# A change to a kernel

A Trainium2 kernel in Tile. Each change is traced through the code before it is run; then its result is given, and at the end why.

## The reference

~~~python
import jax, jax.numpy as jnp
from jax import lax
import numpy as np
D_MODEL = 1024
BATCH = 1
SEQ = 1024
DEPTH = 2
N_MIXERS = 2
N_ATTN_LAYERS = (DEPTH + 1) // 2
N_POOL_LAYERS = DEPTH // 2
GRID_W = 64
EPS = 1e-6
HEAD_DIM = 64
N_HEADS = D_MODEL // HEAD_DIM
N_KV_HEADS = 4
GQA_GROUP = N_HEADS // N_KV_HEADS
Q_BLOCK = 128
ROPE_THETA = 10000.0
ROPE_PAIRS = HEAD_DIM // 4
QKV_DIM = (N_HEADS + 2 * N_KV_HEADS) * HEAD_DIM
POOL_WINDOWS = (2, 4, 8, 16)
N_POOL_GROUPS = len(POOL_WINDOWS)
POOL_GROUP_W = D_MODEL // N_POOL_GROUPS
MEM_LEN = 256
X_HEADS = 4
X_HEAD_DIM = D_MODEL // X_HEADS
D_FF = 2816
CONV_W = 3
kernel_name = "hybrid_axial_gqa_pool_encoder"
def rmsnorm(x, gain):
    x32 = x.astype(jnp.float32)
    y = x32 * lax.rsqrt(jnp.mean(x32 * x32, axis=-1, keepdims=True) + EPS)
    return (y * gain.astype(jnp.float32)).astype(x.dtype)
def axial_rope_tables(seq_len):
    n_rows = seq_len // GRID_W
    row = jnp.repeat(jnp.arange(n_rows, dtype=jnp.float32), GRID_W)
    col = jnp.tile(jnp.arange(GRID_W, dtype=jnp.float32), n_rows)
    inv_freq = ROPE_THETA ** (-jnp.arange(ROPE_PAIRS, dtype=jnp.float32) / ROPE_PAIRS)
    ang = jnp.stack([row[:, None] * inv_freq, col[:, None] * inv_freq], axis=1)
    return jnp.cos(ang), jnp.sin(ang)
def apply_axial_rope(x, cos, sin):
    b, s, h, d = x.shape
    xs = x.astype(jnp.float32).reshape(b, s, h, 2, 2, ROPE_PAIRS)
    x1, x2 = xs[..., 0, :], xs[..., 1, :]
    c = cos[None, :, None]
    sn = sin[None, :, None]
    out = jnp.stack([x1 * c - x2 * sn, x2 * c + x1 * sn], axis=-2)
    return out.reshape(b, s, h, d).astype(x.dtype)
def axial_gqa_attention(h, w_qkv, q_gain, k_gain, w_o):
    b, s, _ = h.shape
    qkv = h @ w_qkv
    q_end = N_HEADS * HEAD_DIM
    k_end = q_end + N_KV_HEADS * HEAD_DIM
    q = qkv[..., :q_end].reshape(b, s, N_HEADS, HEAD_DIM)
    k = qkv[..., q_end:k_end].reshape(b, s, N_KV_HEADS, HEAD_DIM)
    v = qkv[..., k_end:].reshape(b, s, N_KV_HEADS, HEAD_DIM)
    q = rmsnorm(q, q_gain)
    k = rmsnorm(k, k_gain)
    cos, sin = axial_rope_tables(s)
    q = apply_axial_rope(q, cos, sin) * (HEAD_DIM ** -0.5)
    k = apply_axial_rope(k, cos, sin)
    n_blk = s // Q_BLOCK
    qb = q.reshape(b, n_blk, Q_BLOCK, N_KV_HEADS, GQA_GROUP, HEAD_DIM).transpose(1, 0, 3, 4, 2, 5)
    kt = k.transpose(0, 2, 1, 3)
    vt = v.transpose(0, 2, 1, 3)
    def attend_block(q_blk):
        scores = jnp.einsum('bkgqd,bksd->bkgqs', q_blk, kt).astype(jnp.float32)
        p = jax.nn.softmax(scores, axis=-1).astype(vt.dtype)
        return jnp.einsum('bkgqs,bksd->bkgqd', p, vt)
    o = lax.map(attend_block, qb)
    o = o.transpose(1, 0, 4, 2, 3, 5).reshape(b, s, N_HEADS * HEAD_DIM)
    return o @ w_o
def multiscale_pool_mixer(h, w_grp, scale):
    b, s, d = h.shape
    hg = h.astype(jnp.float32).reshape(b, s, N_POOL_GROUPS, POOL_GROUP_W)
    csum = jnp.concatenate(
        [jnp.zeros((b, 1, N_POOL_GROUPS, POOL_GROUP_W), jnp.float32), jnp.cumsum(hg, axis=1)], axis=1)
    t = jnp.arange(s)[:, None]
    win = jnp.array(POOL_WINDOWS, dtype=jnp.int32)[None, :]
    lo = jnp.clip(t - win // 2, 0, s)
    hi = jnp.clip(t + win - win // 2, 0, s)
    s_hi = jnp.take_along_axis(csum, hi[None, :, :, None], axis=1)
    s_lo = jnp.take_along_axis(csum, lo[None, :, :, None], axis=1)
    count = (hi - lo).astype(jnp.float32)[None, :, :, None]
    mixed = (s_hi - s_lo) / count - hg
    y = jnp.einsum('bsgc,gcd->bsgd', mixed, w_grp.astype(jnp.float32)).reshape(b, s, d)
    return (y * scale.astype(jnp.float32)).astype(h.dtype)
def memory_cross_attention(h, mem_n, w_q, w_kv, w_o):
    b, s, _ = h.shape
    m = mem_n.shape[1]
    q = (h @ w_q).reshape(b, s, X_HEADS, X_HEAD_DIM) * (X_HEAD_DIM ** -0.5)
    kv = mem_n @ w_kv
    k = kv[..., :D_MODEL].reshape(b, m, X_HEADS, X_HEAD_DIM)
    v = kv[..., D_MODEL:].reshape(b, m, X_HEADS, X_HEAD_DIM)
    scores = jnp.einsum('bshd,bmhd->bhsm', q, k).astype(jnp.float32)
    p = jax.nn.softmax(scores, axis=-1).astype(v.dtype)
    o = jnp.einsum('bhsm,bmhd->bshd', p, v).reshape(b, s, D_MODEL)
    return o @ w_o
def conv_gated_ffn(h, w_up, conv_w, conv_b, w_down):
    u = h @ w_up
    up = jnp.pad(u, ((0, 0), (1, 1), (0, 0)))
    u = up[:, :-2] * conv_w[0] + up[:, 1:-1] * conv_w[1] + up[:, 2:] * conv_w[2] + conv_b
    gate, val = u[..., :D_FF], u[..., D_FF:]
    return (jax.nn.silu(gate) * val) @ w_down
def setup_inputs(seed: int = 0) -> dict:
    key = jax.random.key(seed)
    ks = jax.random.split(key, 24)
    f32 = jnp.float32
    def nrm(k, shape, scale):
        return jax.random.normal(k, shape, f32) * scale
    def gain(k, shape):
        return 1.0 + 0.05 * jax.random.normal(k, shape, f32)
    na, nb = N_ATTN_LAYERS, N_POOL_LAYERS
    return {
        "x": nrm(ks[0], (BATCH, SEQ, D_MODEL), 1.0),
        "mem": nrm(ks[1], (BATCH, MEM_LEN, D_MODEL), 1.0),
        "attn_norm": gain(ks[2], (na, D_MODEL)),
        "attn_w_qkv": nrm(ks[3], (na, D_MODEL, QKV_DIM), D_MODEL ** -0.5),
        "attn_q_gain": gain(ks[4], (na, HEAD_DIM)),
        "attn_k_gain": gain(ks[5], (na, HEAD_DIM)),
        "attn_w_o": nrm(ks[6], (na, N_HEADS * HEAD_DIM, D_MODEL), (N_HEADS * HEAD_DIM) ** -0.5),
        "pool_norm": gain(ks[7], (nb, D_MODEL)),
        "pool_w": nrm(ks[8], (nb, N_POOL_GROUPS, POOL_GROUP_W, POOL_GROUP_W), POOL_GROUP_W ** -0.5),
        "pool_scale": gain(ks[9], (nb, D_MODEL)),
        "xattn_norm": gain(ks[10], (DEPTH, D_MODEL)),
        "mem_norm": gain(ks[11], (DEPTH, D_MODEL)),
        "xattn_w_q": nrm(ks[12], (DEPTH, D_MODEL, D_MODEL), D_MODEL ** -0.5),
        "xattn_w_kv": nrm(ks[13], (DEPTH, D_MODEL, 2 * D_MODEL), D_MODEL ** -0.5),
        "xattn_w_o": nrm(ks[14], (DEPTH, D_MODEL, D_MODEL), D_MODEL ** -0.5),
        "ffn_norm": gain(ks[15], (DEPTH, D_MODEL)),
        "ffn_w_up": nrm(ks[16], (DEPTH, D_MODEL, 2 * D_FF), D_MODEL ** -0.5),
        "ffn_conv_w": nrm(ks[17], (DEPTH, CONV_W, 2 * D_FF), CONV_W ** -0.5),
        "ffn_conv_b": nrm(ks[18], (DEPTH, 2 * D_FF), 0.02),
        "ffn_w_down": nrm(ks[19], (DEPTH, D_FF, D_MODEL), D_FF ** -0.5),
        "final_norm": gain(ks[20], (D_MODEL,)),
    }
def reference(x, mem, attn_norm, attn_w_qkv, attn_q_gain, attn_k_gain, attn_w_o,
              pool_norm, pool_w, pool_scale,
              xattn_norm, mem_norm, xattn_w_q, xattn_w_kv, xattn_w_o,
              ffn_norm, ffn_w_up, ffn_conv_w, ffn_conv_b, ffn_w_down,
              final_norm):
    ia = 0
    ib = 0
    for i in range(DEPTH):
        if i % N_MIXERS == 0:
            x = x + axial_gqa_attention(rmsnorm(x, attn_norm[ia]), attn_w_qkv[ia],
                                        attn_q_gain[ia], attn_k_gain[ia], attn_w_o[ia])
            ia += 1
        else:
            x = x + multiscale_pool_mixer(rmsnorm(x, pool_norm[ib]), pool_w[ib], pool_scale[ib])
            ib += 1
        x = x + memory_cross_attention(rmsnorm(x, xattn_norm[i]), rmsnorm(mem, mem_norm[i]),
                                       xattn_w_q[i], xattn_w_kv[i], xattn_w_o[i])
        x = x + conv_gated_ffn(rmsnorm(x, ffn_norm[i]), ffn_w_up[i], ffn_conv_w[i],
                               ffn_conv_b[i], ffn_w_down[i])
    return rmsnorm(x, final_norm)
_drawn_inputs = setup_inputs
def setup_inputs(seed=0):
    import zlib
    import numpy as np
    out = dict(_drawn_inputs(seed))
    spreads = {}
    factors = {'attn_norm': 8.0,
     'attn_q_gain': 8.0,
     'attn_k_gain': 8.0,
     'xattn_norm': 7.677,
     'mem_norm': 5.33,
     'ffn_conv_b': 9.59,
     'pool_norm': 3.791,
     'pool_scale': 3.934,
     'ffn_norm': 3.691}
    for name, (base, spread) in spreads.items():
        noise = np.random.default_rng([zlib.crc32(name.encode()), seed]).standard_normal(out[name].shape)
        drawn = base * np.exp(spread * noise) if base else spread * noise
        out[name] = __import__('jax').numpy.asarray(drawn.astype(out[name].dtype))
    for name, factor in factors.items():
        out[name] = (out[name] * factor).astype(out[name].dtype)
    return out
~~~

## The kernel

This version passes the check below. Parts that the changes do not touch are left out, as marked.

~~~python
from contextlib import ExitStack
from functools import partial
import numpy as np
import concourse.bass as bass
import concourse.tile as tile
from concourse import mybir
from concourse.masks import make_identity
F32 = mybir.dt.float32
F32R = mybir.dt.float32r
AF = mybir.ActivationFunctionType
OP = mybir.AluOpType
AX = mybir.AxisListType
P = 128
D = 1024
S = 1024
NT = S // P
NK = D // P
# ... lines 18 to 21 left out
NKV = 4
# ... lines 23 to 25 left out
MEM = 256
XH = 4
XHD = D // XH
FF = 2816
NF = FF // P
PAD = 8
PIECE = P - 2 * PAD
NPIECE = -(-S // PIECE)
LAST = S - (NPIECE - 1) * PIECE
# ... lines 35 to 38 left out
NQ = NF // 2 - 1
# ... lines 40 to 52 left out
    parts = []
    for w in WINDOWS:
        lo, hi = np.clip(t - w // 2, 0, S), np.clip(t + w - w // 2, 0, S)
        inside = (t[:, None] >= lo[None, :]) & (t[:, None] < hi[None, :])
        b = inside / (hi - lo)[None, :].astype(np.float64) - np.eye(S)
        first, last = np.zeros((P, PIECE)), np.zeros((P, LAST))
# ... lines 59 to 61 left out
    return np.ascontiguousarray(np.concatenate(parts, axis=1).astype(np.float32))
def skewed(n, *stages):
    for step in range(n + max(lag for lag, _ in stages)):
        for lag, stage in stages:
            if 0 <= step - lag < n:
                stage(step - lag)
class Slots:
    def __init__(self, tiles):
        self.tiles = tiles
        self.freed = {(i, h): 0 for i in range(len(tiles)) for h in range(2)}
        self.clock = 0
    def whole(self):
        return [i for i in range(len(self.tiles)) if (i, 0) in self.freed and (i, 1) in self.freed]
    def get(self):
        i = min(self.whole(), key=lambda i: max(self.freed[i, 0], self.freed[i, 1]))
        del self.freed[i, 0], self.freed[i, 1]
        return i
    def put(self, *slots):
        self.put_half(*((i, h) for i in slots for h in range(2)))
    def get_half(self):
# ... lines 82 to 87 stand in the diff
            self.freed[h] = self.clock
    def v(self, i, a):
        return self.tiles[i].rearrange("p (a b) -> p a b", a=a)
    def hv(self, h):
        return self.tiles[h[0]][:, h[1] * 1024:(h[1] + 1) * 1024]
# ... lines 93 to 99 stand in the diff
        self.room = {pool: [0.0] * n for pool, n in room.items()}
        self.ops, self.last, self.since, self.users, self.clock = [], {}, {}, {}, 0.0
        self.known, self.pools, self.ended = {}, {}, {}
    def add(self, kind, n, emit, reads=(), writes=(), take=(), uses=(), gives=None, late=None):
# ... lines 104 to 123 left out
    def hold(self, pool, key, ended=lambda: None):
        self.pools[key], self.ended[key] = pool, ended
# ... lines 126 to 136 left out
        uses = {k: len(ops) for k, ops in self.users.items()}
# ... lines 138 to 184 left out
class Seven:
    LO, HI = slice(0, 512), slice(512, 1024)
    def __init__(self, kn, w, columns, X, Xd, gain):
        self.kn, self.nc, self.R = kn, kn.nc, kn.R
        self.w, self.columns, self.X, self.Xd, self.gain = w, columns, X, Xd, gain
        self.H, self.raws, self.place, self.ops, self.bank, self.ps, self.r = {}, {}, {}, {}, {}, {}, {}
# ... lines 191 to 193 left out
    def norm(self, t):
        x = self.X[t]
        self.nc.vector.scalar_tensor_tensor(x, x, self.r.pop(t), self.gain, op0=OP.mult, op1=OP.mult)
    def turn(self, t):
        self.ps[t] = [self.kn.psB() for _ in range(2)]
        for b in range(NK):
            self.nc.tensor.transpose(self.ps[t][b // 4][:, b % 4 * P:(b % 4 + 1) * P],
                                     self.X[t][:, b * P:(b + 1) * P], self.kn.ident)
# ... lines 202 to 208 left out
        lo, hi = self.LO, self.HI
        src = {"T2": self.X[t][:, hi], "T3": self.X[t][:, lo], "T4": self.X[t - 1][:, hi]}[name]
# ... lines 211 to 214 left out
        nc, ps, lo, hi = self.nc, self.ps[t], self.LO, self.HI
# ... lines 216 to 222 left out
        nc, ps, lo, hi = self.nc, self.ps.pop(t), self.LO, self.HI
# ... lines 224 to 234 left out
        x, y, hi = self.X[t - 1], self.X[t], self.HI
        self.sub(e, x[:, hi], x[:, hi], y[:, hi])
    def load(self, f, j):
        c = self.columns(f)[j]
        src = self.w[:, c:c + P].rearrange("(k p) n -> p k n", p=P)
        self.nc.sync.dma_start(out=self.raws[f][j].rearrange("p (k n) -> p k n", k=NK), in_=src)
    def first_load(self, f, n):
        self.raws[f] = [self.kn.scr() for _ in range(n)]
        self.place[f] = [f"raw{f}{j}" for j in range(3)]
# ... lines 244 to 248 left out
    def block(self, f, name):
        j, h = self.AT[name]
        return self.raws[f][j][:, h * 512:(h + 1) * 512]
# ... lines 252 to 256 left out
    def high(self, f, name):
        h = self.ops[f, name] = self.R.get_half()
        self.kn.high(self.halves(h)[0], self.block(f, name))
    def low(self, f, name):
        self.kn.low(*self.halves(self.ops[f, name]), self.block(f, name))
# ... lines 262 to 265 left out
    PRODUCTS = {2: ("A12", "B21", "x", "g", 0), 1: ("A11", "B11", "z", "g", 0), 5: ("S1", "T1", "y", "v", 1),
# ... lines 267 to 269 left out
        R = self.R
        left, right, bank = self.PRODUCTS[n][:3]
# ... lines 272 to 281 left out
    def read(self, f, n, how):
        _, _, bank, name, h = self.PRODUCTS[n]
# ... lines 284 to 287 left out
        if how == "copy":
            self.nc.scalar.copy(out, p)
        else:
            self.nc.vector.tensor_tensor(out=out, in0=p, in1=out, op=OP.add)
# ... lines 292 to 303 stand in the diff
        for i, (n, t) in enumerate(steps):
            gemm(n, t)
            free(n, t)
# ... lines 307 to 319 left out
    def plan_rest(self, plan):
        X = lambda t, h: (f"X{t}", h)
        nc, lo, hi = self.nc, self.LO, self.HI
# ... lines 323 to 327 left out
        def sub(out, p, q, reads, writes, uses=(), late=None):
# ... lines 329 to 331 left out
        ps = lambda g: lambda: self.ps[t][g]
        at = lambda ap, h: lambda: ap[:, h]
        banks = [("turned", g) for g in range(2)]
# ... lines 335 to 351 left out
    def plan_load(self, plan, f, *js):
        for j in js:
            plan.add("load", 1, partial(self.load, f, j), (), [(self.place[f][j], h) for h in range(2)], uses=[self.place[f][j]])
# ... lines 355 to 367 left out
    def plan_product(self, plan, f, n, last):
        left, right, bank, name, h = self.PRODUCTS[n]
# ... lines 370 to 374 left out
        plan.add("product", 12, emit, [op] + [("H", right, t) for t in (1, 3, 5, 7)], [(bank, f)],
                 [("A" if bank == "x" else "B", (bank, f))] if fresh else (), [op] + ([] if fresh else [(bank, f)]),
                 ("half", 4) if last else None)
        u, new = (name, f), n in (2, 5)
        how = "add" if (u, h) in plan.last else "copy"
# ... lines 380 to 385 stand in the diff
        pool = lambda name, **k: ctx.enter_context(tc.tile_pool(name=name, bufs=1, **k))
        self.cst = pool("cst")
# ... lines 388 to 390 left out
        self.R = Slots([self.rp.tile([P, 2048], F32R, name=f"R{i}") for i in range(N_SLOTS)])
        nc = self.nc
        self.ident = self.cst.tile([P, P], F32, name="ident")
        make_identity(nc, self.ident)
        self.WT = {}
        self.mh = self.cst.tile([P, 8], F32, name="mh")
        nc.vector.memset(self.mh, -0.5)
    def psA(self):
        return self.ps.tile([P, 1024], F32, name="pA", bufs=self.banks[0])
    def psB(self):
        return self.ps.tile([P, 512], F32, name="pB", bufs=self.banks[1])
    def psum(self, name, *banks):
        self.banks = banks
        self.ps = self.tc.tile_pool(name=name, bufs=1, space=bass.MemoryType.PSUM, reuse_waits="tile")
        return self.ps
    def scr(self):
        return self.fp.tile([P, 1024], F32, name="scr", bufs=6)
    def stat(self, n, name):
        return self.st.tile([P, n], F32, name=name, bufs=4)
    def high(self, hi, src):
        self.nc.scalar.activation(hi, src, AF.Copy)
    def low(self, hi, lo, src):
        self.nc.vector.tensor_tensor(out=lo, in0=src, in1=hi.bitcast(F32), op=OP.subtract)
    def hi_lo(self, hi, lo, src, scale=None):
# ... lines 415 to 421 left out
    def load_w(self, hi, lo, src, a):
        rv = self.scr().rearrange("p (a b) -> p a b", a=a)
        self.nc.sync.dma_start(out=rv, in_=src)
        self.hi_lo(hi, lo, rv)
    def load_piece(self, w, c0, slots):
        src = w[:, c0:c0 + 256].rearrange("(k p) n -> p k n", p=P)
# ... lines 428 to 430 left out
    def stage_piece(self, w, c0, slots, gs=(0, 1)):
        src = w[:, c0:c0 + 256].rearrange("(k p) n -> p k n", p=P)
        h, l = (self.R_(s).rearrange("p (a b) -> p a b", a=8) for s in slots)
        parts = []
# ... lines 435 to 443 left out
        src = w[:, n * 512:(n + 1) * 512].rearrange("(k p) n -> p k n", p=P)
# ... lines 445 to 463 left out
    def row_rstd(self, x, junk=None):
        ss = self.stat(1, "ss")[:x.shape[0]]
        junk = self.psA() if junk is None else junk
        self.nc.scalar.activation(junk, x, AF.Square, accum_out=ss)
# ... lines 468 to 470 left out
        self.nc.vector.scalar_tensor_tensor(dst, x, r, gain, op0=OP.mult, op1=OP.mult)
# ... lines 472 to 478 left out
    def mm3(self, out, ah, al, bh, bl, start, stop, more=False):
# ... lines 480 to 483 left out
    def put_T(self, slots, t):
        def put(g, p):
            h, l = (self.R.v(s, 4)[:, :, (t % 4) * P:(t % 4 + 1) * P] for s in slots[2 * g:2 * g + 2])
            self.hi_lo(h, l, p)
        return put
# ... lines 489 to 516 stand in the diff
            hs[t] = self.scr()
            self.normed(X[t], gain, hs[t])
# ... lines 519 to 523 left out
    def attention(self):
        nc, R, a, tc = self.nc, self.R, self.a, self.tc
# ... lines 526 to 530 left out
        Q, prs, OT, sums = {}, {}, [], {}
        def scores(u):
            if u in prs:
# ... lines 534 to 540 stand in the diff
                for part in range(2):
                    nc.tensor.matmul(s[:, kh * 512:(kh + 1) * 512], q,
                                     R.v(K[part][kh], 4)[:, kv],
# ... lines 544 to 555 left out
        with tc.tile_pool(name="qk", bufs=1, reuse_waits="tile") as qk, self.psum("psq", 1, 6) as self.ps:
# ... lines 557 to 582 left out
            def lhs(t):
                return lambda k: self.blk(hT[t // 4], k, slice((t % 4) * P, (t % 4 + 1) * P))
# ... lines 585 to 637 left out
            def load(i):
                hs[i] = self.scr()
                nc.sync.dma_start(out=hs[i], in_=xin[i * P:(i + 1) * P, :])
# ... lines 641 to 724 left out
        self.ps = self.ctx.enter_context(self.psum("ps", 2, 4))
        with tc.tile_pool(name="at", bufs=1, reuse_waits="tile") as at:
# ... lines 727 to 733 left out
            def values(u):
# ... lines 735 to 751 left out
                if hh % 2:
                    hi, lo = (R.v(x, 8)[:, hh // 2] for x in OT[j])
# ... lines 754 to 758 left out
            skewed(len(units), (0, scores), (2, turn_p), (3, values))
            R.put(*V, *K[0], *K[1])
        return OT
# ... lines 762 to 802 stand in the diff
        self.load_piece(self.a["xattn_w_q"][i], c * 256, ws)
        return ws
    def cross_q(self, qT, c, half, ws, hT, ms=(0, 1)):
        R = self.R
        wh, wl = (R.v(s, 8) for s in ws)
        if not ms[0]:
            qT[c, half] = R.get()
        qv = R.tiles[qT[c, half]].rearrange("p (m i n) -> p m i n", m=2, i=2)
        for m in ms:
            p = self.psB()
            cols = slice(m * P, (m + 1) * P)
            for k in range(NK):
# ... lines 815 to 823 stand in the diff
            if c:
                ws = self.cross_piece(i, c)
            for half in range(2):
                if (c, half) not in qT:
                    self.cross_q(qT, c, half, ws, hT)
                    ahead()
# ... lines 830 to 851 stand in the diff
            p3 = pr.rearrange("p (h m) -> p h m", h=XH)
            rs = self.stat(4, "sum4")
            for h in range(XH):
                nc.scalar.activation(p3[:, h], s[:, h], AF.Exp, bias=nm[:, h:h + 1], accum_out=rs[:, h:h + 1])
            ri = self.stat(4, "inv4")
# ... lines 857 to 864 stand in the diff
            self.transposed(prs.pop(t), self.put_T(PT[t % 2], t // 2))
        def values(half, ms):
            pt = PT[half]
# ... lines 868 to 870 left out
            for m in ms:
                p = self.psB()
                cols = slice(m * P, (m + 1) * P)
# ... lines 874 to 883 left out
        for t in range(4):
            scores(2 * t + 1)
            turn(2 * t)
        values(0, (0, 1))
        turn(1)
# ... lines 889 to 904 stand in the diff
                return
# ... lines 906 to 918 stand in the diff
        c3 = cw[:2 * NF, :512].rearrange("p (j c) -> p j c", j=4)
        nc.sync.dma_start(out=c3[:, :3], in_=a["ffn_conv_w"][i].rearrange("j (f c) -> f j c", c=P))
        nc.sync.dma_start(out=c3[:, 3], in_=a["ffn_conv_b"][i].rearrange("(f c) -> f c", c=P))
        def turn():
            cp = self.psB()[:, :4 * 2 * NF].rearrange("p (j f) -> p j f", j=4)
            for j in range(4):
                nc.tensor.transpose(cp[:, j, :], c3[:, j, :], self.ident[:2 * NF, :2 * NF])
# ... lines 926 to 950 stand in the diff
        G = self.tc.dram_tile([2 * P, S], F32, name=f"G{i}")
        G7 = self.tc.dram_tile([NQ, P, 7 * 512], F32, name=f"Gs{i}")
        WT = self.WT.pop(i)
        C, fixed, half = {}, {}, U.half
        def taps(name, j):
            def centre(f):
# ... lines 957 to 1000 left out
        PLACE = ("A12", "A22", "S4", "S3", "A11", "S1", "S2")
# ... lines 1002 to 1008 left out
            def add(out, p, q, op, reads, writes, uses=()):
                plan.add("add", 512, lambda: nc.vector.tensor_tensor(out=out(), in0=p(), in1=q(), op=op), reads, writes,
                         uses=uses, late=late)
# ... lines 1012 to 1019 left out
        GA = {}
# ... lines 1021 to 1023 left out
            def fetch():
                GA[raw] = self.scr()
                nc.sync.dma_start(out=GA[raw][:, :w].rearrange("p (q c) -> p q c", c=256),
                                  in_=G7[qs[0]:qs[-1] + 1, :, at:at + 256].rearrange("q p c -> p q c"))
            def high():
                hs = GA[r, g, n] = [R.get_half(), R.get_half()]
                self.high(R.hv(hs[0])[:, :w], GA[raw][:, :w])
            def low():
                h, l = (R.hv(h)[:, :w] for h in GA[r, g, n])
                self.low(h, l, GA.pop(raw)[:, :w])
# ... lines 1034 to 1037 left out
        WD, raws = {}, {}
# ... lines 1039 to 1048 left out
            def high(n, j, h):
                x = WD[q, n] = R.get_half()
                self.high(U.halves(x)[0], raws[q, j][:, h * 512:(h + 1) * 512])
            def low(n, j, h):
                self.low(*U.halves(WD[q, n]), raws[q, j][:, h * 512:(h + 1) * 512])
# ... lines 1054 to 1061 left out
        banks = {}
# ... lines 1063 to 1085 left out
                def back(t=t):
                    X[t] = home[t]
                    nc.sync.dma_start(out=X[t], in_=Xd[t * P:(t + 1) * P, :])
# ... lines 1089 to 1099 left out
        hl, raw = {}, {}
        def plan_operand(plan, kind, f, late):
            o, parts = ("raw", kind, f), [("part", kind, f, j) for j in range(2)]
            def fetch():
                raw[kind, f] = self.scr()
                src = G[(f - 2 * NQ) * P:(f + 1 - 2 * NQ) * P, :] if kind == "g" else wd[f * P:(f + 1) * P, :]
                nc.sync.dma_start(out=raw[kind, f], in_=src)
            def high():
                hs = hl[kind, f] = [R.get_half(), R.get_half()]
                self.high(R.hv(hs[0]), raw[kind, f])
            def low():
                self.low(*(R.hv(h) for h in hl[kind, f]), raw.pop((kind, f)))
            plan.add("load", 1, fetch, [("G", f)] if kind == "g" else (), [o], [("scr", o)])
            plan.add("copy", 1024, high, [o], parts, [("half", None)] * 2, [o])
            plan.add("add", 1024, low, [o, *parts], parts, uses=[o], late=late)
        def main():
# ... lines 1116 to 1154 stand in the diff
                if n == 4:
                    plan_conv(plan, "v", f)
                    plan_gated(plan, f, {0: 4.0, 1: 8.0, 2: 12.0, NF - 2: 8.0, NF - 1: 4.0}.get(f, 14.0))
# ... lines 1158 to 1178 left out
        nc, R, a = self.nc, self.R, self.a
# ... lines 1180 to 1183 left out
        gain = self.st.tile([P, NK], F32, name="pgain")
# ... lines 1185 to 1199 left out
    def pool_mixer(self, X, wp, band, before, done, ready):
        nc, R, a = self.nc, self.R, self.a
        wh, wl = (R.v(s, 8) for s in wp)
        band = band[:, :4 * (2 * PIECE + LAST)].rearrange("p (w c) -> p w c", w=4)
        norm, hT = self.norm_into(X, self.bcast(a["xattn_norm"][1]))
        Y, mT = {}, {}
# ... lines 1206 to 1244 left out
        ws, parts = [], {}
        def load(g):
            if not g:
                ws.extend((R.get(), R.get()))
            parts[g], = self.stage_piece(a["xattn_w_q"][1], 0, ws, (g,))
        qT = {}
# ... lines 1251 to 1261 left out
        with self.tc.manual_schedule():
            for step in range(NT + 8):
                for lag, stage in POOL_ORDER:
                    t = step - lag
                    if stage in ("fetch", "scale", "mix"):
                        last = NT - 1 if stage == "fetch" else NT
                        js = range(last, NPIECE) if t == last else range(t, t + 1) if t < last else []
                    else:
                        js = [t]
# ... lines 1271 to 1273 left out
        R.put(*wp)
        return hT
# ... lines 1276 to 1298 stand in the diff
                if t >= NT - 2:
                    R.put(*O[t % 2])
# ... lines 1301 to 1307 stand in the diff
                gain = self.bcast(a["final_norm"])
                def last(t):
                    h = self.scr()
# ... lines 1311 to 1337 left out
~~~

## The check

Each version is built for the chip and then run in the instruction-level simulator with its race detector on. The run must end, and the outputs must be finite and agree with the reference within bounds. A version can fail by a data race, a semaphore race, a deadlock, NaN or inf, wrong values, a read of memory that it has not written, or a refusal by the build. The simulator fills memory that was never written with NaN and refuses most reads of bytes that still belong to an earlier tile. Tile gives a tile its slot at its first write; tiles of one tag take their slots in the order in which the code first writes them, while other ready work may be reordered; a deadlock over slots is found when the kernel is built.

## Change 1, to the kernel above

~~~diff
--- before.py
+++ after.py
@@ -82,6 +82,15 @@
         h = min(self.freed, key=lambda h: (self.freed[h], (h[0], 1 - h[1]) in self.freed))
         del self.freed[h]
         return h
+    def get_halves(self, n):
+        hs = []
+        for _ in range(n):
+            if self.whole():
+                i = self.get()
+                hs += [(i, 0), (i, 1)]
+            else:
+                hs += [self.get_half(), self.get_half()]
+        return hs
     def put_half(self, *hs):
         self.clock += 1
         for h in hs:
@@ -93,7 +102,7 @@
 class Plan:
     KINDS = {"product": ("PE", 0.0, 0.2267, 0.20), "turn": ("PE", 0.0, 0.109, 0.20), "add": ("DVE", 0.067, 0.00104, 0.12),
              "tap": ("DVE", 0.127, 0.00104, 0.12), "copy": ("ACT", 0.07, 0.00087, 0.135),
-             "centre": ("ACT", 0.26, 0.00087, 0.13), "load": ("SP", 0.0, 0.40, 3.80)}
+             "centre": ("ACT", 0.26, 0.00087, 0.13), "square": ("ACT", 0.09, 0.00104, 1.2), "load": ("SP", 0.0, 0.40, 3.80)}
     AHEAD = 30.0
     def __init__(self, free, room):
         self.free = {"PE": 0.0, "DVE": 0.0, "ACT": 0.0, "SP": 0.0, **free}
@@ -292,12 +301,12 @@
     @staticmethod
     def half(u, h):
         return u.rearrange("p (t h c) -> p h t c", h=2, c=P)[:, h]
-    def begin(self, gemm, add, free, between):
+    def begin(self, gemm, add, free, between, ahead):
         late, split = self.late, self.split
         steps = ((0, 0), (0, 2), (1, 0), (1, 2), (0, 4), (1, 4), (0, 6), (1, 6),
                  (0, 1), (1, 1), (0, 3), (1, 3), (0, 5), (0, 7), (1, 5), (1, 7))
         turns = {3: 0, 4: 2, 6: 4, 8: 6, 10: 1, 12: 3, 15: 5}
-        extras = {1: between, 11: lambda: self.first_load(0, 3), 12: lambda: self.first_load(1, 1),
+        extras = {0: ahead, 4: ahead, 5: between, 6: ahead, 8: ahead, 11: lambda: self.first_load(0, 3), 12: lambda: self.first_load(1, 1),
                   13: lambda: [self.sum(0, n) for n in ("S1", "S2", "S3")],
                   14: lambda: (split(0, "A12", "A11"), late("T2", 1), late("T2", 3)),
                   15: lambda: late("T3", 1)}
@@ -380,6 +389,38 @@
         plan.add(how, 512, partial(self.read, f, n, how),
                  [(bank, f)] + ([(u, h)] if how == "add" else []), [(u, h)], [("scr", u)] if new else (),
                  [(bank, f)] + ([] if new else [u]))
+    REST = ("S2", "sum S4", "S4", "S3", "A22")
+    EVERY = ("A12", "A11", "sum S1", "S1", "sum S2", "sum S3", *REST)
+    def plan_first(self, plan, n, places):
+        for f, js in ((0, (0, 1, 2)), (1, (0,))):
+            for j in js:
+                plan.hold("scr", self.place[f][j])
+        for name in ("A12", "A11"):
+            plan.hold("half", ("op", 0, name))
+        self.raws[1].extend(self.X[t] for t in places[1])
+        self.place[1][1:] = [f"X{t}" for t in places[1]]
+        for f in range(2, n):
+            self.raws[f], self.place[f] = ([what(t) for t in places[f % 2 * 2]] for what in (self.X.__getitem__, "X{}".format))
+        self.plan_left(plan, 0, "S1", *self.REST)
+    @staticmethod
+    def order(n):
+        order = [(2, 0), (1, 0), None, (2, 1), (1, 1), (5, 0), (5, 1), (3, 0), (3, 1), (6, 0), (6, 1), (7, 0), (7, 1),
+                 (4, 0), (2, 2), (4, 1)]
+        for f in range(2, n):
+            order += [(1, f), (5, f), (6, f), (3, f), (7, f)] + ([(2, f + 1)] if f + 1 < n else []) + [(4, f)]
+        return order
+    def plan_step(self, plan, item, count):
+        if item is None:
+            self.plan_rest(plan)
+            self.plan_load(plan, 1, 1)
+            self.plan_left(plan, 1, *self.EVERY)
+            return None, None
+        n, f = item
+        if n == 2 and f > 1:
+            self.plan_load(plan, f, 0, 1)
+            self.plan_left(plan, f, *self.EVERY)
+        self.plan_product(plan, f, n, f == count - 1)
+        return item
 class Kernel:
     def __init__(self, ctx, tc, a, out):
         self.ctx, self.tc, self.nc, self.a, self.out = ctx, tc, tc.nc, a, out
@@ -489,28 +530,6 @@
     def blk(self, slots, k, cols):
         h, l = slots[2 * (k // 4):2 * (k // 4) + 2]
         return self.R.v(h, 4)[:, k % 4, cols], self.R.v(l, 4)[:, k % 4, cols]
-    def project(self, w, lhs, X, norm, free, ahead):
-        ws = None
-        go = []
-        for n in range(2):
-            ws = self.load_rows(w, n)
-            def gemm(t):
-                p = self.psB()
-                for k in range(NK):
-                    self.mm3(p, *lhs(t, k), *self.blk(ws, k, slice(0, 512)), k == 0, k == NK - 1)
-                x = X[t][:, n * 512:(n + 1) * 512]
-                self.nc.vector.tensor_tensor(out=x, in0=p, in1=x, op=OP.add)
-                if n:
-                    norm[0](t)
-                    free(t)
-                    if t == NT - 3:
-                        go.append(ahead())
-            def turn(t):
-                if t == NT - 1:
-                    go[0]()
-                norm[1](t)
-            skewed(NT, (0, gemm), *([(1, turn)] if n else []))
-            self.R.put(*ws)
     def norm_into(self, X, gain):
         hT, hs = [], {}
         def first(t):
@@ -534,7 +553,7 @@
                 return
             j, hh, i = units[u]
             kv = hh // 4
-            c0 = (j % 2) * 256 + i * P
+            c0 = (j % 2 + 2 * i) * P
             q = R.v(Q[kv, j // 2], 4)[:, hh % 4, c0:c0 + P]
             s = self.psA()
             for kh in range(2):
@@ -762,41 +781,48 @@
     def memory_T(self, i):
         nc, R = self.nc, self.R
         gain = self.bcast(self.a["mem_norm"][i])
-        mT = [R.get(), R.get()]
+        mT = R.get_halves(2)
         for t in range(MEM // P):
             h = self.scr()
             nc.sync.dma_start(out=h, in_=self.a["mem"][0][t * P:(t + 1) * P, :])
             self.normed(h, gain, h)
             def put(g, p, t=t):
-                hi, lo = (R.v(s, 8)[:, 4 * g:4 * g + 4, t * P:(t + 1) * P] for s in mT)
-                self.hi_lo(hi, lo, p)
+                self.hi_lo(*self.memory_part(mT, g, t), p)
             self.transposed(h, put)
         return mT
-    def memory(self, i, mT):
+    def memory_part(self, mT, g, t):
+        return (self.R.hv(h).rearrange("p (k n) -> p k n", k=4)[:, :, t * P:(t + 1) * P] for h in mT[2 * g:2 * g + 2])
+    def quarter(self, hs, k, cols=slice(0, 256)):
+        return (self.R.hv(h).rearrange("p (k n) -> p k n", k=4)[:, k % 4, cols] for h in hs[k // 4 * 2:k // 4 * 2 + 2])
+    def memory(self, i, mT, first=None):
         nc, R = self.nc, self.R
         w = self.a["xattn_w_kv"][i]
         kT, v = [R.get(), R.get()], [R.get(), R.get()]
-        mh, ml = (R.v(s, 8) for s in mT)
         def part(c):
-            ws = [R.get(), R.get()]
-            self.load_piece(w, c * 256, ws)
-            wh, wl = (R.v(s, 8) for s in ws)
+            if first and not c:
+                ws = first
+            else:
+                ws = R.get_halves(2)
+                src = w[:, c * 256:(c + 1) * 256].rearrange("(k p) n -> p k n", p=P)
+                for g in range(2):
+                    h, l = (R.hv(x).rearrange("p (k n) -> p k n", k=4) for x in ws[2 * g:2 * g + 2])
+                    self.load_w(h, l, src[:, 4 * g:4 * g + 4, :], 4)
             for m in range(2):
                 p = self.psB()[:, :256]
                 cols = slice(m * P, (m + 1) * P)
                 for k in range(NK):
                     if c < 4:
-                        self.mm3(p, wh[:, k, cols], wl[:, k, cols], mh[:, k], ml[:, k], k == 0, k == NK - 1)
+                        self.mm3(p, *self.quarter(ws, k, cols), *self.quarter(mT, k), k == 0, k == NK - 1)
                     else:
-                        self.mm3(p, mh[:, k, cols], ml[:, k, cols], wh[:, k], wl[:, k], k == 0, k == NK - 1)
+                        self.mm3(p, *self.quarter(mT, k, cols), *self.quarter(ws, k), k == 0, k == NK - 1)
                 if c < 4:
                     self.hi_lo(R.v(kT[0], 8)[:, 2 * c + m], R.v(kT[1], 8)[:, 2 * c + m], p)
                 else:
                     cc = slice((c - 4) * 256, (c - 3) * 256)
                     self.hi_lo(R.v(v[0], 2)[:, m, cc], R.v(v[1], 2)[:, m, cc], p)
-            R.put(*ws)
+            R.put_half(*ws)
             if c == 7:
-                R.put(*mT)
+                R.put_half(*mT)
         return kT, v, part
     def cross_piece(self, i, c):
         ws = [self.R.get(), self.R.get()]
@@ -815,9 +841,102 @@
                 bh, bl = self.blk(hT[half], k, slice(0, 512))
                 self.mm3(p, wh[:, k, cols], wl[:, k, cols], bh, bl, k == 0, k == NK - 1)
             self.hi_lo(qv[:, m, 0], qv[:, m, 1], p, XHD ** -0.5)
-    def cross(self, i, hT, qT, ws):
-        nc, R = self.nc, self.R
-        ahead = self.down_sums(i)
+    def queries(self, i, lhs, X, free, ws):
+        nc, R, a = self.nc, self.R, self.a
+        Xd = self.tc.dram_tile([S, D], F32, name=f"Xq{i}")
+        U = Seven(self, a["xattn_w_q"][i], lambda f: (2 * f * P, (2 * f + 1) * P), X, Xd, self.bcast(a["xattn_norm"][i]))
+        steps = self.rows_by(lhs, X, free, ws)
+        ahead, plan_sums = self.down_sums(i)
+        q, nf, mem = {}, D // (2 * P), {}
+        def plan_split(plan, name, f, late):
+            u, c = (name, f), 2 * f + (name == "v")
+            parts = [("q", c, j) for j in range(2)]
+            def high():
+                hs = q[c] = [R.get_half(), R.get_half()]
+                nc.scalar.activation(R.hv(hs[0]), U.bank[f][name], AF.Copy, scale=XHD ** -0.5)
+            def low():
+                h, l = (R.hv(x) for x in q[c])
+                nc.vector.scalar_tensor_tensor(l, U.bank[f].pop(name), XHD ** -0.5, h.bitcast(F32), op0=OP.mult, op1=OP.subtract)
+            ins = [(u, 0), (u, 1)]
+            plan.add("copy", 1024, high, ins, parts, [("half", None)] * 2, [u], late=late)
+            plan.add("tap", 1024, low, [*ins, *parts], parts, uses=[u], late=late)
+        def plan_memory(plan):
+            def gain():
+                mem["gain"] = self.bcast(a["mem_norm"][i])
+            plan.add("load", 1, gain, (), ["mgain"], [("scr", "mgain")])
+            for t in range(MEM // P):
+                h, banks = f"mem{t}", [("mturned", t, g) for g in range(2)]
+                def fetch(t=t):
+                    mem[t] = self.scr()
+                    nc.sync.dma_start(out=mem[t], in_=a["mem"][0][t * P:(t + 1) * P, :])
+                def square(t=t):
+                    mem["r", t] = self.row_rstd(mem[t])
+                def norm(t=t):
+                    nc.vector.scalar_tensor_tensor(mem[t], mem[t], mem["r", t], mem["gain"], op0=OP.mult, op1=OP.mult)
+                def turn(t=t):
+                    mem["ps", t] = [self.psB() for _ in range(2)]
+                    for b in range(NK):
+                        nc.tensor.transpose(mem["ps", t][b // 4][:, b % 4 * P:(b % 4 + 1) * P],
+                                            mem[t][:, b * P:(b + 1) * P], self.ident)
+                def part(g, j, t=t):
+                    if "T" not in mem:
+                        mem["T"] = R.get_halves(2)
+                    hi, lo = self.memory_part(mem["T"], g, t)
+                    src = mem["ps", t][g].rearrange("p (a b) -> p a b", a=4)
+                    self.low(hi, lo, src) if j else self.high(hi, src)
+                plan.add("load", 1, fetch, (), [h], [("scr", h)])
+                plan.add("square", 1024, square, [h], [("r", h)], [("A", ("junk", t))], [h, ("junk", t)])
+                plan.add("tap", 1024, norm, [h, ("r", h), "mgain"], [h], uses=[h, "mgain"])
+                plan.add("turn", 8, turn, [h], banks, [("B", k) for k in banks], [h])
+                for g in range(2):
+                    k = ("mT", t, g)
+                    plan.add("copy", 512, partial(part, g, 0), [banks[g]], [k], () if t + g else [("half", None)] * 4, banks[g:g + 1],
+                             late=1.5)
+                    plan.add("add", 512, partial(part, g, 1), [banks[g], k], [k], uses=banks[g:g + 1], late=2.0)
+            for g in range(2):
+                raw, parts = ("kraw", g), [("kw", g, j) for j in range(2)]
+                def fetch(g=g):
+                    mem["raw", g] = self.scr()
+                    nc.sync.dma_start(out=mem["raw", g].rearrange("p (k n) -> p k n", k=4),
+                                      in_=a["xattn_w_kv"][i][:, :256].rearrange("(k p) n -> p k n", p=P)[:, 4 * g:4 * g + 4])
+                def high(g=g):
+                    hs = mem["w", g] = [R.get_half(), R.get_half()]
+                    self.high(R.hv(hs[0]), mem["raw", g])
+                def low(g=g):
+                    self.low(*(R.hv(h) for h in mem["w", g]), mem["raw", g])
+                plan.add("load", 1, fetch, (), [raw], [("scr", raw)])
+                plan.add("copy", 1024, high, [raw], parts, [("half", None)] * 2, [raw], late=3.0)
+                plan.add("add", 1024, low, [raw, *parts], parts, uses=[raw], late=3.0)
+        def main():
+            U.begin(*steps, lambda: None, lambda: None)
+            U.H["T4"] = [R.get(), R.get()]
+            plan = Plan({"DVE": 6.5, "ACT": 4.9}, {"scr": 2, "A": 2, "B": 4, "half": len(R.freed)})
+            U.plan_first(plan, nf, {1: (1, 3), 0: (5, 7, 0), 2: (1, 3, 2)})
+            done = set()
+            for item in U.order(nf):
+                if item == (7, nf - 1):
+                    plan_memory(plan)
+                n, f = U.plan_step(plan, item, nf)
+                if item is None:
+                    for k in range(4):
+                        plan_sums(plan, 20.0 + 13.0 * k, (("X4", "X6"), (X[4], X[6])))
+                done.add(item)
+                if n in (3, 6) and {(3, f), (6, f)} <= done:
+                    plan_split(plan, "g", f, 8.0)
+                if n == 4:
+                    plan_split(plan, "v", f, 8.0 if f < nf - 1 else 3.0)
+            for t in range(NT):
+                def back(t=t):
+                    nc.sync.dma_start(out=X[t], in_=Xd[t * P:(t + 1) * P, :])
+                plan.add("load", 1, back, (), [(f"X{t}", j) for j in range(2)], late=4.0)
+            plan.run()
+        with self.tc.manual_schedule():
+            main()
+        return (lambda c, t: (R.hv(h)[:, t * P:(t + 1) * P] for h in q[c])), (
+            lambda t: t == NT - 1 and R.put_half(*(h for hs in q.values() for h in hs))), mem["T"], ahead, mem["w", 0] + mem["w", 1]
+    def cross_queries(self, i, hT, qT, ws):
+        R = self.R
+        ahead, _ = self.down_sums(i)
         for c in range(XH):
             if c == 1:
                 mT = self.memory_T(i)
@@ -830,22 +949,23 @@
                 if c == XH - 1:
                     R.put(*hT[half])
             R.put(*ws)
-        kT, v, memory_part = self.memory(i, mT)
+        def block(c, t):
+            qv = R.tiles[qT[c // 2, t // 4]].rearrange("p (m i n) -> p m i n", m=2, i=2)
+            return (qv[:, c % 2, j, (t % 4) * P:(t % 4 + 1) * P] for j in range(2))
+        return block, lambda t: t % 4 == 3 and R.put(*(qT[h, t // 4] for h in range(XH))), mT, ahead
+    def cross(self, i, q, free, mT, ahead, first=None):
+        nc, R = self.nc, self.R
+        kT, v, memory_part = self.memory(i, mT, first)
         for c in range(4):
             memory_part(c)
-            ahead()
         kh, kl = (R.v(s, 8) for s in kT)
         vh, vl = (R.v(s, 2) for s in v)
         prs, PT, O = {}, {}, []
         def scores(t):
-            half = t // 4
-            tc_ = slice((t % 4) * P, (t % 4 + 1) * P)
             s = self.psA().rearrange("p (h m) -> p h m", h=XH)
             for h in range(XH):
-                qv = R.tiles[qT[h, half]].rearrange("p (m i n) -> p m i n", m=2, i=2)
                 for k in range(2):
-                    self.mm3(s[:, h], qv[:, k, 0, tc_], qv[:, k, 1, tc_], kh[:, 2 * h + k], kl[:, 2 * h + k],
-                             k == 0, k == 1)
+                    self.mm3(s[:, h], *q(2 * h + k, t), kh[:, 2 * h + k], kl[:, 2 * h + k], k == 0, k == 1)
             nm = self.stat(4, "nm4")
             nc.vector.tensor_reduce(nm, s, axis=AX.X, op=OP.max, negate=True)
             pr = prs[t] = self.scr()
@@ -857,8 +977,7 @@
             nc.vector.reciprocal(ri, rs)
             for h in range(XH):
                 nc.gpsimd.tensor_scalar(p3[:, h], p3[:, h], ri[:, h:h + 1], 1.0, op0=OP.mult, op1=OP.mult)
-            if t % 4 == 3:
-                R.put(*(qT[h, half] for h in range(XH)))
+            free(t)
         def turn(t):
             if t < 2:
                 PT[t] = [R.get() for _ in range(4)]
@@ -889,16 +1008,30 @@
         values(0, (2, 3))
         turn(3)
         turn(5)
+        ahead()
         values(0, (4, 5))
         turn(7)
+        ahead()
         values(0, (6, 7))
+        ahead()
+        R.put(*kT)
+        ws = self.load_rows(self.a["xattn_w_o"][i], 0)
         values(1, range(NK))
-        R.put(*kT, *v)
-        return O
+        R.put(*v)
+        return O, ws, ahead
     def down_sums(self, i):
         nc, wd = self.nc, self.a["ffn_w_down"][i]
         WT = self.WT[i] = [self.tc.dram_tile([4, P, 512], F32, name=f"Wt{i}_{q}") for q in range(NQ)]
-        raws, todo = {}, iter(range(NQ + 1))
+        raws, todo, waiting = {}, iter(range(NQ + 1)), []
+        def load(q, j):
+            nc.sync.dma_start(out=raws[q][j], in_=wd[(2 * q + j) * P:(2 * q + j + 1) * P, :])
+        def at(q, b):
+            return raws[q][b // 2][:, b % 2 * 512:(b % 2 + 1) * 512]
+        def subtract(q, out, x, y):
+            nc.vector.tensor_tensor(out=at(q, out), in0=at(q, x), in1=at(q, y), op=OP.subtract)
+        def store(q, n, b):
+            nc.sync.dma_start(out=WT[q][n], in_=at(q, b))
+        STEPS = ((0, 0, 1, 0), (2, 1, 3, 1), (1, 3, 3, 0), (3, 2, 2, 3))
         def ahead():
             q = next(todo, None)
             if q is None:
@@ -906,13 +1039,42 @@
             if q < NQ:
                 raws[q] = [self.scr() for _ in range(2)]
                 for j in range(2):
-                    nc.sync.dma_start(out=raws[q][j], in_=wd[(2 * q + j) * P:(2 * q + j + 1) * P, :])
-            if q:
-                (b11, b12), (b21, b22) = ((r[:, :512], r[:, 512:]) for r in raws.pop(q - 1))
-                for n, out, x, y in ((0, b11, b12, b11), (2, b12, b22, b12), (1, b22, b22, b11), (3, b21, b21, b22)):
-                    nc.vector.tensor_tensor(out=out, in0=x, in1=y, op=OP.subtract)
-                    nc.sync.dma_start(out=WT[q - 1][n], in_=out)
-        return ahead
+                    load(q, j)
+            if waiting:
+                p = waiting.pop()
+                for n, out, x, y in STEPS:
+                    subtract(p, out, x, y)
+                    store(p, n, out)
+            waiting.append(q)
+        def planned(plan, late, tiles=None):
+            q = next(todo)
+            raw = tiles[0] if tiles else [("wsum", q, j) for j in range(2)]
+            spot = [(raw[b // 2], b % 2) for b in range(4)]
+            def first():
+                raws[q] = tiles[1] if tiles else [self.scr() for _ in range(2)]
+                for j in range(2):
+                    load(q, j)
+            plan.add("load", 2, first, (), spot, () if tiles else [("scr", k) for k in raw], raw, late=late)
+            for n, out, x, y in STEPS:
+                plan.add("add", 512, partial(subtract, q, out, x, y), [spot[x], spot[y]], [spot[out]], uses=raw, late=late + 5.0)
+                plan.add("load", 1, partial(store, q, n, out), [spot[out]], uses=raw, late=late + 7.0)
+        return ahead, planned
+    def rows_by(self, lhs, X, free, ws):
+        nc, R = self.nc, self.R
+        def gemm(n, t):
+            ps[t] = self.psB()
+            for k in range(NK):
+                self.mm3(ps[t], *lhs(t, k), *self.blk(ws[n], k, slice(0, 512)), k == 0, k == NK - 1)
+        def add(n, t):
+            x = X[t][:, n * 512:(n + 1) * 512]
+            nc.vector.tensor_tensor(out=x, in0=ps.pop(t), in1=x, op=OP.add)
+        def freed(n, t):
+            if t == NT - 1:
+                R.put(*ws[n])
+            if n:
+                free(t)
+        ps = {}
+        return gemm, add, freed
     def conv_table(self, i):
         nc, a = self.nc, self.a
         cw = self.scr()
@@ -926,25 +1088,11 @@
             self.cv = self.cst.tile([P, 4, 2 * NF], F32, name="conv")
             nc.vector.tensor_copy(self.cv, cp)
         return turn
-    def ffn(self, i, w, lhs, X, free, late):
+    def ffn(self, i, w, lhs, X, free, late, ws, ahead):
         nc, R, a = self.nc, self.R, self.a
         Xd = self.tc.dram_tile([S, D], F32, name=f"Xd{i}")
         U = Seven(self, a["ffn_w_up"][i], lambda f: (f * P, (NF + f) * P), X, Xd, self.bcast(a["ffn_norm"][i]))
-        def gemm(n, t):
-            ps[t] = self.psB()
-            for k in range(NK):
-                self.mm3(ps[t], *lhs(t, k), *self.blk(ws[n], k, slice(0, 512)), k == 0, k == NK - 1)
-        def add(n, t):
-            x = X[t][:, n * 512:(n + 1) * 512]
-            nc.vector.tensor_tensor(out=x, in0=ps.pop(t), in1=x, op=OP.add)
-        def freed(n, t):
-            if t == NT - 1:
-                R.put(*ws[n])
-            if n:
-                free(t)
-        ps = {}
-        ws = [self.load_rows(w, n) for n in range(2)]
-        return self.ffn_main(i, U, X, Xd, late, partial(U.begin, gemm, add, freed, self.conv_table(i)))
+        return self.ffn_main(i, U, X, Xd, late, partial(U.begin, *self.rows_by(lhs, X, free, [ws, self.load_rows(w, 1)]), self.conv_table(i), ahead))
     def ffn_main(self, i, U, X, Xd, late, begin):
         nc, R = self.nc, self.R
         wd = self.a["ffn_w_down"][i]
@@ -1116,39 +1264,15 @@
             begin()
             U.H["T4"] = [R.get(), R.get()]
             plan = Plan({"DVE": 6.5, "ACT": 4.9}, {"scr": 2, "A": 2, "B": 4, "half": len(R.freed)})
-            for f, js in ((0, (0, 1, 2)), (1, (0,))):
-                for j in js:
-                    plan.hold("scr", U.place[f][j])
-            for name in ("A12", "A11"):
-                plan.hold("half", ("op", 0, name))
             places = {1: (1, 3), 0: (5, 7, 0), 2: (1, 3, 2)}
             fixed.update({0: X[4], 1: X[6]})
-            U.raws[1].extend(X[t] for t in places[1])
-            U.place[1][1:] = [f"X{t}" for t in places[1]]
-            for f in range(2, NF):
-                U.raws[f], U.place[f] = ([what(t) for t in places[f % 2 * 2]] for what in (X.__getitem__, "X{}".format))
-            order = [(2, 0), (1, 0), None, (2, 1), (1, 1), (5, 0), (5, 1), (3, 0), (3, 1), (6, 0), (6, 1), (7, 0), (7, 1),
-                     (4, 0), (2, 2), (4, 1)]
-            for f in range(2, NF):
-                order += [(1, f), (5, f), (6, f), (3, f), (7, f)] + ([(2, f + 1)] if f + 1 < NF else []) + [(4, f)]
-            rest = ("S2", "sum S4", "S4", "S3", "A22")
-            every = ("A12", "A11", "sum S1", "S1", "sum S2", "sum S3", *rest)
-            U.plan_left(plan, 0, "S1", *rest)
+            U.plan_first(plan, NF, places)
             done = set()
             phase = plan_phase(plan, places[0] + places[2] + (4, 6))
-            for item in order:
+            for item in U.order(NF):
                 if item == (4, NF - 1):
                     next(phase)
-                if item is None:
-                    U.plan_rest(plan)
-                    U.plan_load(plan, 1, 1)
-                    U.plan_left(plan, 1, *every)
-                    continue
-                n, f = item
-                if n == 2 and f > 1:
-                    U.plan_load(plan, f, 0, 1)
-                    U.plan_left(plan, f, *every)
-                U.plan_product(plan, f, n, f == NF - 1)
+                n, f = U.plan_step(plan, item, NF)
                 done.add(item)
                 if n in (3, 6) and {(3, f), (6, f)} <= done:
                     plan_conv(plan, "g", f)
@@ -1276,23 +1400,21 @@
     def run(self):
         nc, R, a = self.nc, self.R, self.a
         OT = self.attention()
+        ws = [self.load_rows(a["attn_w_o"][0], 0)]
         xp = self.ctx.enter_context(self.tc.tile_pool(name="xres", bufs=1, reuse_waits="tile"))
         X = [xp.tile([P, D], F32, name=f"X{t}") for t in range(NT)]
         for t in range(NT):
+            if t == NT - 2:
+                ws.append(self.load_rows(a["attn_w_o"][0], 1))
             nc.sync.dma_start(out=X[t], in_=a["x"][0][t * P:(t + 1) * P, :])
         def lhs(t, k):
-            return (R.v(s, 8)[:, k, (t % 2) * P:(t % 2 + 1) * P] for s in OT[t // 2])
+            return (R.v(s, 8)[:, k, t % 4 // 2 * P:(t % 4 // 2 + 1) * P] for s in OT[t // 4 * 2 + t % 2])
         def free(t):
-            if t % 2:
-                R.put(*OT[t // 2])
+            if t % 4 >= 2:
+                R.put(*OT[t // 4 * 2 + t % 2])
         ready = {}
-        def cross_ahead(i, hT):
-            ready["q"] = {}, self.cross_piece(i, 0)
-            return lambda: self.cross_q(ready["q"][0], 0, 0, ready["q"][1], hT)
-        norm, hT = self.norm_into(X, self.bcast(a["xattn_norm"][0]))
-        self.project(a["attn_w_o"][0], lhs, X, norm, free, lambda: cross_ahead(0, hT))
         for i in range(2):
-            O = self.cross(i, hT, *ready["q"])
+            O, ws, ahead = self.cross(i, *(self.cross_queries(i, hT, *ready["q"]) if i else self.queries(i, lhs, X, free, ws)))
             def lhs(t, k):
                 return self.blk(O[t % 2], k, slice(t // 2 * P, (t // 2 + 1) * P))
             def free(t):
@@ -1301,7 +1423,7 @@
             def late():
                 if i == 0:
                     ready["pool"] = self.pool_weights()
-            rest, done = self.ffn(i, a["xattn_w_o"][i], lhs, X, free, late)
+            rest, done = self.ffn(i, a["xattn_w_o"][i], lhs, X, free, late, ws, ahead)
             if i == 0:
                 hT = self.pool_mixer(X, *ready["pool"], rest, done, ready)
             else:
~~~

### Trace

1. The diff in order:
 - `get_halves`: takes `2n` halves from the `Slots` bookkeeping.
 - `KINDS`: gains `"square"` on ACT.
 - `begin`: gains an `ahead` argument, at steps 0, 4, 6, 8.
 - `plan_first`, `order`, `plan_step`: moved out of `ffn_main`.
 - `project`: removed.
 - `c0` in `scores`, with `lhs`/`free` in `run`: new row order of `OT`.
 - `memory_T`, `memory`: use halves instead of whole slots.
 - `queries`: new, a seven-product form of `xattn_w_q` over tags `scr`, `pA`, `pB`, the R halves, DRAM `Xq{i}`.
 - `cross`: takes `q, free, mT, ahead, first`, loads the first half of `xattn_w_o` early.
 - `down_sums`: split into `ahead` and `planned`.
 - `rows_by`, `ffn`, `run`: rewired.

2. Do the new `OT` columns agree with the readers? `c0 = (j % 2 + 2 * i) * P` inside `Q[kv, j // 2]` gives row block t = 4(j//2) + j%2 + 2i. For j=1, i=1, t=3. The reader takes `OT[t // 4 * 2 + t % 2]`, column block `t % 4 // 2`: for t=3, `OT[1]`, block 1. For t=4, `OT[2]`, block 0; for t=7, `OT[3]`, block 1. These agree.

3. Is an `OT` pair freed early? The second-half steps run t = 0, 2, 4, 6, 1, 3, 5, 7. `free` puts `OT[0]` at 2, `OT[2]` at 6, `OT[1]` at 3 and `OT[3]` at 7, each after its partner. `ws[0]` goes at (0,7), the last n=0 step, and `ws[1]` at (1,7). No later reader remains.

4. Does `down_sums` cover every q? NQ = 22//2 − 1 = 10, so `todo` has 11 entries. Layer 0: `plan_sums` four times takes 0–3, `cross` calls `ahead` three times for 4–6, and `begin` four times for 7–10. At 10 nothing loads and `waiting.pop()` is 9, so all ten are stored. Layer 1 has about seven calls in `cross_queries`, then three, then four; the surplus ends at `q is None`. `STEPS` row (1,3,3,0) uses block 0 after its overwrite, as the old `b22 - b11` did, and (3,2,2,3) uses the new block 3. The values are unchanged.

5. Can the `planned` sums tread on X4 or X6? The keys are ("X4", 0/1) and ("X6", 0/1), the names `plan_rest` uses through `X = lambda t, h`. They are added after `plan_rest`, so the loads follow the reads of X there. No weight place names 4 or 6: {1: (1,3), 0: (5,7,0), 2: (1,3,2)}. Each next q writes the same keys the previous steps read. The bookkeeping inside `Plan.add` is left out; real memory order is Tile's from the emitted accesses.

6. Is the residual kept? `norm` overwrites `X[t]` in place. `Xd` is handed to `Seven` as in `ffn`, whose stores are in left-out lines. `back(t)` then reloads all eight tiles with writes on both halves of X{t}, after the weight uses of those keys. Tile orders the DRAM read behind the store. The later `xattn_w_o` addition therefore meets the unnormalized residual.

7. Are the query chunks laid out as `cross` reads them? Columns for f are 2f·128 and (2f+1)·128, so "g" is chunk 2f and "v" is 2f+1; nf = 4 gives chunks 0–7. `half` views u as (t h c), natural row order, so `R.hv(h)[:, t*P:(t+1)*P]` is row block t. `scores` asks for `q(2 * h + k, t)` against `kh[:, 2 * h + k]`, and both carry channel (2h+k)·128. The scale enters both the high part and `scalar_tensor_tensor` before the subtraction. The high op reads u before the low op pops it, because low reads `parts`.

8. Loop ends of `order(4)`: the f=3 items are (1,3), (5,3), (6,3), (3,3), (7,3), (4,3), with (2,3) before (4,2). "g" splits at (6,0), (6,1), then (3,2), (3,3), each once; "v" splits at each (4,f). `None` returns `(None, None)` and matches neither test, in `ffn_main` too as far as printed.

9. Memory path. `get_halves(2)` yields four halves, high/low for k 0–3 then k 4–7, 1024 columns each = 4×256. `memory_part` writes columns t·128; `quarter` reads `hs[k // 4 * 2 : +2]`. `first` is `mem["w",0] + mem["w",1]` in the same h, l, h, l order and holds columns 0–255, which is c = 0. Both t and both g write `T` before reading, and `low` writes kw before `part(0)`. In `T`, only `t + g == 0` takes halves, matching the creation if that op is emitted first; keys in the plan follow list or release order, which is left out.

10. Legality. The `square` writes junk to `pA` in FP32; `turn` writes FP32 transposes to two `pB` tiles; DVE subtracts one PSUM input and one SBUF input. The Trainium skill's PSUM page permits ACT and DVE there with 4-byte dtypes and at most one tensor input from PSUM for DVE. GpSimd still touches only SBUF, `p3` among it.

11. `scr`, six buffers: in `ffn.begin` the gain, `cw`, and two pairs at steps 0 and 4 make 6. `cw` is read at step 5, and q = 10 allocates none, so the four `first_load` tiles at steps 11 and 12 have room once pair 9 is consumed at step 8. In `queries` four held plus room 2 is the same as in `ffn`, and each new tile names its users.

12. R halves: H takes seven rights of two slots, 28 halves. The q chunks need 16 and memory 8. Before (2,3), the first product that gives 4 back, up to five chunks (10 halves) may sit beside the operands. The room is `len(R.freed)`; `N_SLOTS` and the plan's release rule are left out. The splits carry `late`, so they may wait. In `cross`, q is put at t = 7; `scores(7)` precedes `turn(1)`, so 8 + 2 + 2 + 4 slots stand before `PT[1]`. Fragmentation of whole slots is possible, but no printed line shows a shortage.

13. Weighing: indices, counts and frees close. The riskiest new access is the reuse of X4 and X6 for weight sums, closed by the shared ("X4", h) keys and the later `back`. The remaining doubt is slot pressure in `queries`, which would show as a failed build or a deadlock. A pass is the forecast.

Verdict before the run: it passes the check (chance of passing: 74 in 100).

### Result

The version passed the check. It also gave the right result on a Trainium2 chip.

## Why change 1 passed

A near version gave wrong values:

~~~text
output 0 (1, 1024, 1024): relative error 1.410e+00 (under 2e-2 is asked for); farthest at (0, 322, 834): -5.905028343200684 for 2.5789413452148438
~~~

From that version to this one:

~~~diff
--- before.py
+++ after.py
@@ -1023,5 +1023,5 @@
         nc, wd = self.nc, self.a["ffn_w_down"][i]
         WT = self.WT[i] = [self.tc.dram_tile([4, P, 512], F32, name=f"Wt{i}_{q}") for q in range(NQ)]
-        raws, todo = {}, iter(range(NQ + 1))
+        raws, todo, waiting = {}, iter(range(NQ + 1)), []
         def load(q, j):
             nc.sync.dma_start(out=raws[q][j], in_=wd[(2 * q + j) * P:(2 * q + j + 1) * P, :])
@@ -1041,9 +1041,10 @@
                 for j in range(2):
                     load(q, j)
-            if q - 1 in raws:
+            if waiting:
+                p = waiting.pop()
                 for n, out, x, y in STEPS:
-                    subtract(q - 1, out, x, y)
-                    store(q - 1, n, out)
-                del raws[q - 1]
+                    subtract(p, out, x, y)
+                    store(p, n, out)
+            waiting.append(q)
         def planned(plan, late, tiles=None):
             q = next(todo)
~~~

The fragile place is the hand-over in layer 0 from `planned` to `ahead`, which share `raws` and `todo`. `planned` takes q = 0 to 3 with `(X[4], X[6])` as `tiles[1]`, subtracts and stores them itself, and never removes them from `raws`. The first `ahead()` in `cross` draws q = 4.

In the near version `if q - 1 in raws` is then true for 3. It runs `subtract(3, ...)` and `store(3, ...)` again on X[4] and X[6]. By then `back` has reloaded the residual there, so all four blocks of those tiles become differences, and `WT[3]` receives residual data in place of weight sums. Tile orders these accesses, so nothing races: the values stay finite and the message is a relative error of 1.410e+00. The farthest element, row 322, lies in tile 2 rather than 4 or 6, so a bad `WT[3]`, which serves every row, is the likely source there.

In the passing version only `ahead` appends to `waiting`. At q = 4 the list is empty, and each later call pops a q that `ahead` itself loaded; q = 10 pops 9. The deciding rule comes from the code.

The trace in hindsight. The forecast was right. Step 4 came nearest: it counted 0–3 planned, 4–6 in `cross`, 7–10 in `begin`, and popped 9 at the end. It never tested the first `ahead`, q = 4, with `waiting` empty and `raws[3]` still naming X[4] and X[6], so the hand-over stayed unexamined. Step 13 named the reuse of X4 and X6 as riskiest, but credited plan keys and `back`; the near version has both and fails.

Steps 5, 6, 9 and 12 rested partly on left-out lines: `Plan.add`, the `Xd` stores, the release order and `N_SLOTS`. The pass settles step 12's doubt about slots, since the build went through; of step 9's emission order it shows only that no harm came of it.

To carry over. When work drawn from one shared counter is split between a planned path and a call-by-call path, run the first call after the hand-over by hand and check that its "previous item" test cannot pick up an item the other path has already finished in reused tiles.
